# A change to a kernel

A Trainium2 kernel in Tile. Each change is traced through the code before it is run; then its result is given, and at the end why.

## The inputs

From the reference program:

~~~python
D_MODEL = 1024
BATCH = 1
SEQ = 1024
DEPTH = 4
N_MIXERS = 3
EPS = 1e-6
N_GLA = (DEPTH + 2) // 3
N_SGU = (DEPTH + 1) // 3
N_FOX = DEPTH // 3
GLA_HEADS = 4
GLA_DK = D_MODEL // (2 * GLA_HEADS)
GLA_DV = D_MODEL // GLA_HEADS
GLA_KD = GLA_HEADS * GLA_DK
GLA_VD = GLA_HEADS * GLA_DV
GLA_RANK = 16
GLA_NORMALIZER = 16.0
GLA_CHUNK = 64
GLA_IN = 2 * GLA_KD + 2 * GLA_VD + GLA_RANK
SGU_WIDTH = D_MODEL
SGU_GROUPS = 4
SGU_GDIM = SGU_WIDTH // SGU_GROUPS
SGU_CHUNK = 128
SGU_IN = 3 * SGU_WIDTH
FOX_HEADS = 16
FOX_DH = 64
FOX_AD = FOX_HEADS * FOX_DH
FOX_BLOCK = 128
FOX_IN = 4 * FOX_AD + FOX_HEADS
FORGET_BIAS_INIT = 2.0
kernel_name = "hybrid_gla_sgu_fox_trunk"
_drawn_inputs = setup_inputs
def setup_inputs(seed: int = 0) -> dict:
    key = jax.random.key(seed)
    ks = jax.random.split(key, 32)
    D = D_MODEL
    nrm = lambda k, shape, s: jax.random.normal(k, shape, jnp.float32) * s
    return {
        "x": nrm(ks[0], (BATCH, SEQ, D), 1.0),
        "c": nrm(ks[1], (BATCH, D), 1.0),
        "norm_pre_g": 1.0 + nrm(ks[2], (DEPTH, D), 0.1),
        "norm_post_g": 1.0 + nrm(ks[3], (DEPTH, D), 0.1),
        "w_mod": nrm(ks[4], (DEPTH, D, 3 * D), D ** -0.5),
        "b_mod": nrm(ks[5], (DEPTH, 3 * D), 0.01),
        "gla_w_in": nrm(ks[6], (N_GLA, D, GLA_IN), D ** -0.5),
        "gla_w_a2": nrm(ks[7], (N_GLA, GLA_RANK, GLA_KD), GLA_RANK ** -0.5),
        "gla_b_a": nrm(ks[8], (N_GLA, GLA_KD), 0.1),
        "gla_g_head": 1.0 + nrm(ks[9], (N_GLA, GLA_HEADS, GLA_DV), 0.1),
        "gla_w_out": nrm(ks[10], (N_GLA, GLA_VD, D), GLA_VD ** -0.5),
        "sgu_w_in": nrm(ks[11], (N_SGU, D, SGU_IN), D ** -0.5),
        "sgu_ln_g": 1.0 + nrm(ks[12], (N_SGU, SGU_WIDTH), 0.1),
        "sgu_ln_b": nrm(ks[13], (N_SGU, SGU_WIDTH), 0.1),
        "sgu_w_s": nrm(ks[14], (N_SGU, SGU_GROUPS, SGU_CHUNK, SGU_CHUNK), SGU_CHUNK ** -0.5),
        "sgu_b_s": 1.0 + nrm(ks[15], (N_SGU, SGU_GROUPS, SGU_CHUNK), 0.1),
        "sgu_w_out": nrm(ks[16], (N_SGU, SGU_WIDTH, D), SGU_WIDTH ** -0.5),
        "fox_w_in": nrm(ks[17], (N_FOX, D, FOX_IN), D ** -0.5),
        "fox_b_f": FORGET_BIAS_INIT + nrm(ks[18], (N_FOX, FOX_HEADS), 0.1),
        "fox_g_q": 1.0 + nrm(ks[19], (N_FOX, FOX_DH), 0.1),
        "fox_g_k": 1.0 + nrm(ks[20], (N_FOX, FOX_DH), 0.1),
        "fox_w_out": nrm(ks[21], (N_FOX, FOX_AD, D), FOX_AD ** -0.5),
    }
def setup_inputs(seed=0):
    import zlib
    import numpy as np
    out = dict(_drawn_inputs(seed))
    spreads = {}
    factors = {'fox_b_f': 25.896, 'fox_g_q': 2.889, 'fox_g_k': 2.991}
    for name, (base, spread) in spreads.items():
        noise = np.random.default_rng([zlib.crc32(name.encode()), seed]).standard_normal(out[name].shape)
        drawn = base * np.exp(spread * noise) if base else spread * noise
        out[name] = __import__('jax').numpy.asarray(drawn.astype(out[name].dtype))
    for name, factor in factors.items():
        out[name] = (out[name] * factor).astype(out[name].dtype)
    return out
~~~

## The kernel

This version passes the check below. Parts that the changes do not touch are left out, as marked.

~~~python
from contextlib import ExitStack
import concourse.bass as bass
import concourse.tile as tile
from concourse import mybir
from concourse.masks import make_identity
from concourse._compat import with_exitstack
F32 = mybir.dt.float32
F32R = mybir.dt.float32r
U32 = mybir.dt.uint32
AF = mybir.ActivationFunctionType
ALU = mybir.AluOpType
AX = mybir.AxisListType
P = 128
SEQ = 1024
D = 1024
NT = SEQ // P
KT = D // P
EPS = 1e-6
BIG = 1.0e30
GLA_H, GLA_DK, GLA_DV = 4, 128, 256
LEVELS = (64, 32, 16, 8, 4, 2, 1)
FOX_H, FOX_DH = 16, 64
class Trunk:
    def __init__(self, ctx, tc, a, out, layers):
        self.tc, self.nc, self.a, self.out, self.layers = tc, tc.nc, a, out, layers
        PS = bass.MemoryType.PSUM
        pool = lambda name, bufs, **kw: ctx.enter_context(tc.tile_pool(name=name, bufs=bufs, **kw))
# ... lines 28 to 30 left out
        self.sp = pool("sp", 29)
        self.tp = pool("tp", 2)
        self.mp = pool("mp", 4)
        self.pj = pool("pj", 3, space=PS)
        self.pm = pool("pm", 3, space=PS)
        self.pb = pool("pb", 2, space=PS)
        self.dp = pool("dp", 1, space=bass.MemoryType.DRAM)
        self.n = 0
        self.bg = []
        self.wseq, self.wdone, self.wnext = [], [], 0
        self.filler, self.pace, self.due = [], 1, 0
    def nm(self, s):
        self.n += 1
        return f"{s}_{self.n}"
    def s2(self, shape, dt=F32):
        return self.sp.tile([P] + shape, dt, tag="s2", name=self.nm("s2"))
    def s2f(self, shape, dt=F32):
        return self.sp.tile([P] + shape, dt, tag="s2", name=self.nm("s2"))
    def small(self, shape, dt=F32, tag="sm", bufs=None):
        return self.mp.tile([P] + shape, dt, tag=tag, name=self.nm(tag), bufs=bufs)
    def ps(self, tag="pj"):
        p = {"pj": self.pj, "pm": self.pm, "pb": self.pb}[tag]
        return p.tile([P, 512], F32, tag=tag, name=self.nm(tag))
    def setup(self):
        nc, cp, a = self.nc, self.cp, self.a
        self.ident = cp.tile([P, P], F32, name="ident")
        make_identity(nc, self.ident)
        self.ones = cp.tile([P, P], F32, name="ones")
        nc.vector.memset(self.ones, 1.0)
        self.half = cp.tile([P, 8], F32, name="neghalf")
        nc.vector.memset(self.half, -0.5)
        self.junk = cp.tile([P, 256], mybir.dt.bfloat16, name="junk")
        L = a["norm_pre_g"].shape[0]
        rows = cp.tile([P, P], F32, name="rows")
# ... lines 65 to 67 left out
        def put(key, ap, cnt):
            nonlocal n
            nc.sync.dma_start(out=rows[n:n + cnt, 0:ap.shape[1]], in_=ap)
            self.vcol[key] = n
            n += cnt
# ... lines 73 to 84 left out
        pt = self.ps("pm")
        nc.tensor.transpose(pt[:, 0:P], rows, self.ident)
        self.vec = cp.tile([P, P], F32, name="vec")
        nc.vector.tensor_copy(self.vec, pt[:, 0:P])
        c0 = self.vcol["c"]
        th = cp.tile([P, KT], F32, name="cth")
        nc.scalar.activation(th, self.vec[:, c0:c0 + KT], AF.Tanh, scale=0.5)
        nc.vector.scalar_tensor_tensor(th, th, 1.0, self.vec[:, c0:c0 + KT], op0=ALU.add, op1=ALU.mult)
        self.cond = cp.tile([P, KT], F32, name="cond")
        nc.vector.tensor_scalar(self.cond, th, 0.5, None, op0=ALU.mult)
        g0 = self.vcol["ghead"]
        self.ghalf = cp.tile([P, 16], F32, name="ghalf")
        nc.vector.tensor_scalar(self.ghalf, self.vec[:, g0:g0 + 16], 0.5, None, op0=ALU.mult)
        self.lmask = cp.tile([P, len(LEVELS), P], U32, name="lmask")
        self.upper = cp.tile([P, P], F32, name="upper")
# ... lines 100 to 110 left out
        for li in range(len(LEVELS)):
            nc.vector.tensor_tensor(self.lmask[:, li, :], same[li], same[li + 1], op=ALU.subtract)
        self.cmix = [cp.tile([P, 2, P], F32, name=f"cmix{i}") for i in range(2)]
        self.turn = 0
        for t in self.cmix:
            nc.gpsimd.memset(t, 0.0)
        self.hTh = self.hp.tile([P, KT, SEQ], F32R, name="hTh")
        self.hTl = self.hp.tile([P, KT, SEQ], F32R, name="hTl")
        self.xd = [self.dp.tile([SEQ, D], F32, name=f"xd{i}") for i in range(max(1, len(self.layers) - 1))]
        self.yd = [self.dp.tile([SEQ, D], F32, name=f"yd{i}") for i in range(len(self.layers))]
# ... lines 121 to 123 left out
    def mod_pieces(self, l, cols, eng, wide=False):
        nc, a = self.nc, self.a
        if cols[0] < 4:
            self.G[l] = self.cp.tile([P, KT], F32, name=f"G{l}")
            self.SH[l] = self.cp.tile([P, KT], F32, name=f"SH{l}")
        else:
            self.gg[l] = self.cp.tile([P, D], F32, tag="gg", name=f"gg{l}", bufs=1)
        G, SH, gg = self.G[l], self.SH[l], self.gg[l]
        pieces = []
        def col(j):
            st = {}
            def begin():
                acc = self.sp.tile([P, 512], F32, tag="md", name=self.nm("md"), bufs=3)
                nc.gpsimd.memset(acc, 0.0)
                nc.sync.dma_start(out=acc[0:1, :], in_=a["b_mod"][l:l + 1, j * 512:(j + 1) * 512])
                st["acc"] = acc
            def step(kp):
                w = [self.s2([512]) if wide else self.sp.tile([P, 512], F32, tag="md", name=self.nm("md"), bufs=3)
                     for _ in range(2)]
                for i in range(2):
                    kt = 2 * kp + i
                    nc.sync.dma_start(out=w[i], in_=a["w_mod"][l, kt * P:(kt + 1) * P, j * 512:(j + 1) * 512])
                    e = eng[j % len(eng)]
                    e.scalar_tensor_tensor(st["acc"], w[i], self.cond[:, kt:kt + 1], st["acc"],
                                           op0=ALU.mult, op1=ALU.add)
# ... lines 149 to 151 left out
                    pt = self.ps("pm")
# ... lines 153 to 166 left out
                    pt = self.ps("pm")
# ... lines 168 to 174 left out
        return pieces
    def background(self, n):
        for _ in range(min(n, len(self.bg))):
            self.bg.pop(0)()
    def load_w(self, srcs):
        nc = self.nc
        ncol = sum(s.shape[1] for s in srcs)
        parts = []
        for p4 in range(2):
            raw = self.wp.tile([P, 4, ncol], F32, tag="wraw", name=self.nm("wraw"), bufs=2)
# ... lines 185 to 190 left out
            hi = self.wp.tile([P, 4, ncol], F32R, tag="whl", name=self.nm("whi"))
            lo = self.wp.tile([P, 4, ncol], F32R, tag="whl", name=self.nm("wlo"))
# ... lines 193 to 195 left out
        return lambda kt: (parts[kt // 4][0][:, kt % 4, :], parts[kt // 4][1][:, kt % 4, :])
    def plan(self, srcs):
        self.wseq.append(srcs)
    def getw(self):
        while len(self.wdone) < min(self.wnext + 2, len(self.wseq)):
            self.wdone.append(self.load_w(self.wseq[len(self.wdone)]))
        w = self.wdone[self.wnext]
        self.wnext += 1
        return w
    def mm3(self, ps, lh, ll, rh, rl, first, last):
        nc = self.nc
        nc.tensor.matmul(ps, lh, rh, start=first, stop=False)
        nc.tensor.matmul(ps, lh, rl, start=False, stop=False)
        nc.tensor.matmul(ps, ll, rh, start=False, stop=last)
    def proj_tok(self, w, t, ncol, c0=0):
        ps = self.ps("pj")
        ts = slice(t * P, (t + 1) * P)
        for kt in range(KT):
            wh, wl = w(kt)
            self.mm3(ps[:, 0:ncol], self.hTh[:, kt, ts], self.hTl[:, kt, ts],
                     wh[:, c0:c0 + ncol], wl[:, c0:c0 + ncol], kt == 0, kt == KT - 1)
        return ps
    def tick(self):
        self.due += self.pace
        while self.due >= 1:
            self.due -= 1
            self.step()
    def step(self):
        while self.filler and next(self.filler[0], self) is self:
            self.filler.pop(0)
    def drain(self):
        while self.filler:
            self.step()
        self.due = 0
    def fill(self, gen, pace=1):
        self.filler.append(gen)
        self.pace = pace
    def proj_feat(self, w, c0, hf, between=None):
        ps = self.ps("pj")
        ts = slice(hf * 512, (hf + 1) * 512)
        for kt in range(KT):
            wh, wl = w(kt)
            self.mm3(ps, wh[:, c0:c0 + P], wl[:, c0:c0 + P], self.hTh[:, kt, ts], self.hTl[:, kt, ts],
                     kt == 0, kt == KT - 1)
            if between is not None and kt == 3:
                between()
        return ps
    def rsq(self, ss, n, scale, bias=EPS):
        nc = self.nc
        r = self.small([n], tag=f"r{n}")
        nc.gpsimd.tensor_scalar(r, ss, scale, bias, op0=ALU.mult, op1=ALU.add)
        nc.gpsimd.tensor_tensor(r, r, self.half[:, 0:1].to_broadcast([P, n]) if n > 8 else self.half[:, 0:n], op=ALU.pow)
        return r
    def entry_n(self, xt):
        nc = self.nc
        ss = self.small([1], tag="ss1")
        xn = self.tp.tile([P, D], F32, tag="x", name=self.nm("xn"), bufs=4)
        nc.scalar.activation(xn, xt, AF.Square, accum_out=ss)
        r = self.rsq(ss, 1, 1.0 / D)
        nc.vector.tensor_scalar(xn, xt, r, None, op0=ALU.mult)
        return xn
    def entry_a(self, xn):
        nc = self.nc
        pts = []
        for k4 in range(2):
            pt = self.ps("pm")
            for i in range(4):
                kt = k4 * 4 + i
                nc.tensor.transpose(pt[:, i * P:(i + 1) * P], xn[:, kt * P:(kt + 1) * P], self.ident)
            pts.append(pt)
        return pts
    def entry_b(self, l, t, k4, src, h32):
        nc = self.nc
        G, SH = self.G[l], self.SH[l]
        ks, ts = slice(k4 * 4, (k4 + 1) * 4), slice(t * P, (t + 1) * P)
        for i in range(4):
            kt = k4 * 4 + i
            if i < 2:
                nc.vector.tensor_scalar(h32[:, i, :], src[:, i * P:(i + 1) * P], G[:, kt:kt + 1], SH[:, kt:kt + 1],
                                        op0=ALU.mult, op1=ALU.add)
            else:
                nc.scalar.activation(h32[:, i, :], src[:, i * P:(i + 1) * P], AF.Identity, scale=G[:, kt:kt + 1],
                                     bias=SH[:, kt:kt + 1])
        hi = self.hTh[:, ks, ts]
        nc.scalar.copy(hi, h32)
        e = nc.vector if k4 else nc.gpsimd
        e.tensor_tensor(self.hTl[:, ks, ts], h32, hi.bitcast(F32), op=ALU.subtract)
    def entry(self, l, t, xn):
        for k4, pt in enumerate(self.entry_a(xn)):
            self.entry_b(l, t, k4, pt, self.s2([4, P]))
    def plan_out(self, w_out):
        for _ in range(2):
            for cb in range(4):
                self.plan([w_out[:, cb * 256:(cb + 1) * 256]])
    def out_proj(self, li, l, x_src):
        nc = self.nc
        nxt = self.layers[li + 1] if li + 1 < len(self.layers) else None
        for hf in range(2):
            o = [[self.s2([512]) for _ in range(2)] for _ in range(4)]
            ss = [self.small([4], tag="so4", bufs=8) for _ in range(4)]
            for cb in range(4):
                w = self.getw()
                for t in range(4):
                    ps = self.proj_tok(w, hf * 4 + t, 256)
                    with self.tc.high_priority():
                        nc.vector.tensor_tensor(o[t][cb // 2][:, (cb % 2) * 256:(cb % 2) * 256 + 256], ps[:, 0:256],
                                                self.gg[l][:, cb * 256:(cb + 1) * 256], op=ALU.mult)
                        nc.scalar.activation(self.junk, ps[:, 0:256], AF.Square, accum_out=ss[t][:, cb:cb + 1])
                    self.tick()
                self.background(1)
            self.drain()
            self.fill(self.post(li, nxt, hf, o, ss, x_src))
        if nxt is None:
            self.drain()
    def post(self, li, nxt, hf, o, ss, x_src):
        nc = self.nc
        dst = self.out if nxt is None else self.xd[li]
        def load(t):
            xt = self.tp.tile([P, D], F32, tag="x", name=self.nm("x"), bufs=4)
            nc.sync.dma_start(out=xt, in_=x_src[(hf * 4 + t) * P:(hf * 4 + t + 1) * P, :])
            return xt
        def head(t, xt):
            tt = hf * 4 + t
            s1 = self.small([1], tag="ss1")
            nc.vector.reduce_sum(s1, ss[t], axis=AX.X)
            r = self.rsq(s1, 1, 1.0 / D)
            for c in range(2):
                cs = slice(c * 512, (c + 1) * 512)
                nc.vector.scalar_tensor_tensor(xt[:, cs], o[t][c], r, xt[:, cs], op0=ALU.mult, op1=ALU.add)
            nc.sync.dma_start(out=dst[tt * P:(tt + 1) * P, :], in_=xt)
            return None if nxt is None else self.entry_n(xt)
        def tail(t, xn):
            if nxt is not None:
                self.entry(nxt, hf * 4 + t, xn)
        xt = [load(0), load(1)]
        prev = None
        for t in range(4):
            xn = head(t, xt[t])
            if t < 2:
                xt.append(load(t + 2))
            yield
            if prev is not None:
                tail(t - 1, prev)
                yield
            prev = xn
        tail(3, prev)
        yield
    def split_feat(self, li, hf, kept, kts=range(KT)):
        nc = self.nc
        ts = slice(hf * 512, (hf + 1) * 512)
        for kt in kts:
            if kt in kept:
                y = kept[kt][hf]
            else:
                y = self.s2([512])
                nc.sync.dma_start(out=y, in_=self.yd[li][kt * P:(kt + 1) * P, ts])
            nc.scalar.copy(self.hTh[:, kt, ts], y)
            e = nc.vector if kt % 2 else nc.gpsimd
            e.tensor_tensor(self.hTl[:, kt, ts], y, self.hTh[:, kt, ts].bitcast(F32), op=ALU.subtract)
            yield
    def split_tok(self, li, t, kept, yscale):
        nc = self.nc
        ts = slice(t * P, (t + 1) * P)
        ya, yb = self.s2([512]), self.s2([256])
        nc.sync.dma_start(out=ya, in_=self.yd[li][ts, 0:512])
        nc.sync.dma_start(out=yb, in_=self.yd[li][ts, 512:768])
        for k4 in range(2):
            pt = self.ps("pm")
# ... lines 364 to 378 left out
    def gla(self, li, l, x_src):
        nc, a = self.nc, self.a
        j = l // 3
        w_in, w_out = a["gla_w_in"][j], a["gla_w_out"][j]
        QO, KO, VO, ZO, AO = 0, 512, 1024, 2048, 3072
        R = 16
# ... lines 385 to 393 left out
        q, k, v, b, o, r = {}, {}, {}, {}, {}, {}
        def plan_v(h):
            self.plan([w_in[:, VO + h * 256:VO + (h + 1) * 256]] + ([w_in[:, AO:AO + R]] if h == 0 else []))
        def plan_qk(h):
            self.plan([w_in[:, QO + h * P:QO + (h + 1) * P], w_in[:, KO + h * P:KO + (h + 1) * P]])
        def plan_z(h):
            self.plan([w_in[:, ZO + h * 256:ZO + (h + 1) * 256]])
        def do_v(h, w, hf):
            ncol = 256 + R if h == 0 else 256
            if h == 0:
                al = self.small([4, R], tag="al")
            for t in range(hf * 4, hf * 4 + 4):
                ps = self.proj_tok(w, t, ncol)
                if t % 2 == 0:
                    v[h, t // 2] = self.s2([2, 256])
                with self.tc.high_priority():
                    nc.scalar.copy(v[h, t // 2][:, t % 2, :], ps[:, 0:256])
                if h == 0:
                    nc.vector.tensor_copy(al[:, t % 4, :], ps[:, 256:256 + R])
                self.tick()
            if h == 0:
                pt = self.ps("pm")
                for t in range(4):
                    nc.tensor.transpose(pt[0:R, t * P:(t + 1) * P], al[:, t, :], self.ident)
                nc.scalar.copy(alT[hf][0:R], pt[0:R, :])
                nc.vector.tensor_tensor(alT[hf][32:32 + R], pt[0:R, :], alT[hf][0:R].bitcast(F32), op=ALU.subtract)
                nc.scalar.copy(alT[hf][64:64 + R], pt[0:R, :])
        def do_qk(h, w, hf):
            qk = self.tp.tile([P, 2, 512], F32, tag="x", name=self.nm("qk"), bufs=4)
            q[h, hf], k[h, hf] = qk[:, 0, :], qk[:, 1, :]
            ps = self.proj_feat(w, 0, hf, self.tick)
            with self.tc.high_priority():
                nc.scalar.activation(q[h, hf], ps, AF.Copy, scale=GLA_DK ** -0.5)
            self.tick()
            ps = self.proj_feat(w, P, hf, self.tick)
            with self.tc.high_priority():
                nc.vector.tensor_copy(k[h, hf], ps)
            self.tick()
# ... lines 432 to 435 left out
                ps = self.ps("pm")
# ... lines 437 to 449 left out
        IS = 1.0 / 16.0
        yscale = self.ghalf[:, j * 8:j * 8 + 8]
        state = {}
        def mix(h, hf):
# ... lines 454 to 487 left out
            lps = {}
            def scores(n, et):
                if n % 2 == 0:
                    lps[0] = self.ps("pb").rearrange("p (l i t) -> p l i t", l=2, t=P)
                lp = lps[0]
                for i in range(2):
                    nc.tensor.matmul(lp[:, n % 2, i, :], et[:, i * P:(i + 1) * P], et[:, (i + 2) * P:(i + 3) * P],
                                     start=True, stop=True)
                for i in range(2):
                    nc.vector.copy_predicated(cm[:, i, :], self.lmask[:, n, :], lp[:, n % 2, i, :])
            ets = {}
            LAG = 3
# ... lines 500 to 503 left out
                    pa = self.ps("pm")
# ... lines 505 to 509 left out
                    pt = self.ps("pm")
# ... lines 511 to 520 left out
            pt = self.ps("pm")
# ... lines 522 to 527 left out
            for c in range(4):
# ... lines 529 to 531 left out
                if cg < NT - 1:
                    pu = self.ps("pm")
                    nc.tensor.matmul(pu[:, 0:256], keT[:, c, :], vt, start=True, stop=True)
                    sn = self.tp.tile([P, 256], F32, tag="st", name=self.nm("st"), bufs=2)
# ... lines 536 to 540 left out
                po = self.ps("pm")
# ... lines 542 to 569 left out
        order = [("v", 1), ("qk", 1), ("v", 2), ("qk", 2), ("z", 0), ("v", 3), ("qk", 3), ("z", 1), ("z", 2), ("z", 3)]
        plan_v(0)
        plan_qk(0)
        for kind, h in order:
            {"v": plan_v, "qk": plan_qk, "z": plan_z}[kind](h)
        self.plan_out(w_out)
        def steps():
            for h in range(GLA_H):
                for hf in range(2):
                    yield from mix(h, hf)
        wv, wq = self.getw(), self.getw()
        for hf in range(2):
# ... lines 582 to 586 left out
        for kind, h in order:
# ... lines 588 to 601 left out
    def sgu(self, li, l, x_src):
        nc, a = self.nc, self.a
        j = l // 3
        w_in, w_out = a["sgu_w_in"][j], a["sgu_w_out"][j]
        v = [[None, None] for _ in range(NT)]
        st = [self.small([2, 6], tag="bn", bufs=NT) for _ in range(NT)]
        def do_v(g, w, t):
            ps = self.proj_tok(w, t, 256)
            if g % 2 == 0:
                v[t][g // 2] = self.s2([512])
            nc.scalar.activation(v[t][g // 2][:, (g % 2) * 256:(g % 2) * 256 + 256], ps[:, 0:256], AF.Gelu_apprx_tanh)
            if g % 2 == 1:
                nc.vector.bn_stats(st[t][:, g // 2, :], v[t][g // 2])
            self.tick()
        def norm(t):
            mv = self.small([2], tag="mv")
            nc.vector.bn_aggr(mv, st[t])
            r = self.rsq(mv[:, 1:2], 1, 1.0)
            for c in range(2):
                nc.vector.tensor_scalar(v[t][c], v[t][c], mv[:, 0:1], r, op0=ALU.subtract, op1=ALU.mult)
                nc.gpsimd.tensor_tensor(v[t][c], v[t][c], lg[c], op=ALU.mult)
                nc.gpsimd.tensor_tensor(v[t][c], v[t][c], lb[c], op=ALU.add)
# ... lines 624 to 631 left out
        for hf in range(2):
# ... lines 633 to 641 left out
        pt = self.ps("pm")
# ... lines 643 to 660 left out
        for g in range(4):
# ... lines 662 to 672 left out
                    pm = self.ps("pb")
# ... lines 674 to 681 left out
            if g == 3:
                kept = {6: y[0], 7: y[1]}
                self.fill(self.split_feat(li, 0, kept), 4)
            self.zgate(li, self.getw(), g, y, g == 3)
            self.background(2)
        self.drain()
        self.fill(self.split_feat(li, 1, kept), 1)
        self.out_proj(li, l, x_src)
    def zgate(self, li, w, g, y, keep):
        nc = self.nc
        for hf in range(2):
            for fb in range(2):
                ps = self.proj_feat(w, fb * P, hf)
                th = self.s2([512])
                with self.tc.high_priority():
                    self.silu2(th, ps)
                yt = y[fb][hf]
                nc.vector.scalar_tensor_tensor(yt, yt, 0.5, th, op0=ALU.mult, op1=ALU.mult)
                if not keep:
                    f0 = g * 256 + fb * P
                    nc.sync.dma_start(out=self.yd[li][f0:f0 + P, hf * 512:(hf + 1) * 512], in_=yt)
                elif hf:
                    self.tick()
    def fox(self, li, l, x_src):
        nc, a = self.nc, self.a
        j = l // 3
        w_in, w_out = a["fox_w_in"][j], a["fox_w_out"][j]
        AD = FOX_H * FOX_DH
        nfd = self.dp.tile([FOX_H, SEQ], F32, name=f"nf{l}")
        nfT = [self.s2([512])[0:FOX_H] for _ in range(2)]
        mneg = self.cp.tile([P, P], F32, name=f"mneg{l}")
        nc.gpsimd.memset(mneg, 0.0)
        nc.gpsimd.affine_select(out=mneg, in_=mneg, pattern=[[-1, P]], compare_op=ALU.is_ge, fill=-BIG,
                                base=0, channel_multiplier=1)
        gq = self.small([1], tag="gq", bufs=1)
        nc.vector.tensor_scalar(gq, self.vec[:, self.vcol["gq"]:self.vcol["gq"] + 1], FOX_DH ** -0.5, None, op0=ALU.mult)
        gk = self.vec[:, self.vcol["gk"]:self.vcol["gk"] + 1]
        bf = self.vec[0:FOX_H, self.vcol["bf"]:self.vcol["bf"] + 1]
        def forget(hf, al):
            pt = self.ps("pm")
            for t in range(4):
                nc.tensor.transpose(pt[0:FOX_H, t * P:(t + 1) * P], al[:, t, :], self.ident)
            f = pt[0:FOX_H, :]
            t1, mn = self.s2([512])[0:FOX_H], self.s2([512])[0:FOX_H]
            nc.scalar.activation(t1, f, AF.Abs, bias=bf)
            nc.vector.tensor_scalar(mn, f, bf, 0.0, op0=ALU.add, op1=ALU.min)
            nc.scalar.activation(t1, t1, AF.Exp, scale=-1.0)
            nc.scalar.activation(t1, t1, AF.Ln, bias=1.0)
            nc.vector.tensor_tensor(t1, t1, mn, op=ALU.subtract)
            for c in range(4):
                c0 = c * P
                init = nfT[hf][:, c0 - 1:c0] if c else (nfT[0][:, 511:512] if hf else 0.0)
                nc.vector.tensor_tensor_scan(nfT[hf][:, c0:c0 + P], self.ones[0:FOX_H], t1[:, c0:c0 + P], init,
                                             op0=ALU.mult, op1=ALU.add)
            nc.sync.dma_start(out=nfd[:, hf * 512:(hf + 1) * 512], in_=nfT[hf])
        def raw(w, hf, ncol=256, al=None):
            r = []
            for t in range(hf * 4, hf * 4 + 4):
                ps = self.proj_tok(w, t, ncol)
                if t % 2 == 0:
                    r.append(self.s2([2, 256]))
                with self.tc.high_priority():
                    nc.scalar.copy(r[-1][:, t % 2, :], ps[:, 0:256])
                if al is not None:
                    nc.vector.tensor_copy(al[:, t % 4, :], ps[:, 256:272])
                self.tick()
            return r
        def do_v(g, w, hf):
            al = self.small([4, 16], tag="al") if g == 0 else None
            r = raw(w, hf, 272 if g == 0 else 256, al)
            if g == 0:
                forget(hf, al)
            return r
        def do_qk(w, hf):
            r = raw(w, hf)
            ss = self.small([4, 4], tag="ssq")
            for i in range(2):
                sq = self.s2([2, 256])
                nc.gpsimd.tensor_tensor(sq, r[i], r[i], op=ALU.mult)
                nc.vector.reduce_sum(ss[:, 2 * i:2 * i + 2, :], sq.rearrange("p i (h d) -> p i h d", d=FOX_DH), axis=AX.X)
            rs = self.rsq(ss.rearrange("p t h -> p (t h)"), 16, 1.0 / FOX_DH).rearrange("p (t h) -> p t h", h=4)
            for i in range(2):
                rv = r[i].rearrange("p i (h d) -> p i h d", d=FOX_DH)
                nc.vector.tensor_tensor(rv, rv, rs[:, 2 * i:2 * i + 2, :].unsqueeze(3).to_broadcast([P, 2, 4, FOX_DH]),
                                        op=ALU.mult)
            return r
        own, oth = (slice(0, 64), slice(64, P)), (slice(64, P), slice(0, 64))
        def flip(src, c0, hf, scale):
            pt = self.ps("pm")
            for t in range(4):
                nc.tensor.transpose(pt[:, t * P:(t + 1) * P], src[hf * 2 + t // 2][:, t % 2, c0:c0 + P], self.ident)
            hi = [self.s2([512], F32R) for _ in range(2)]
            for i in range(2):
                nc.scalar.activation(hi[i][own[i]], pt[own[i]], AF.Copy, scale=scale[own[i]])
            return pt, hi
        def flip_q(src, hf):
            pt, hi = flip(src, 0, hf, gq)
            lo = self.s2([512], F32R)
            for i in range(2):
                nc.vector.scalar_tensor_tensor(lo[own[i]], pt[own[i]], gq[own[i]], hi[i][own[i]].bitcast(F32),
                                               op0=ALU.mult, op1=ALU.subtract)
                nc.vector.tensor_copy(hi[i][oth[i]], hi[i][own[i]].bitcast(F32))
            return hi + [lo]
        def flip_k(src, hf):
            pt, hi = flip(src, P, hf, gk)
            for i in range(2):
                nc.vector.scalar_tensor_tensor(hi[i][oth[i]], pt[own[i]], gk[own[i]], hi[i][own[i]].bitcast(F32),
                                               op0=ALU.mult, op1=ALU.subtract)
            return hi
        def attn(pr, qk, v, y):
            ks, nf = [], []
            vc = (pr % 2) * P
            for hb in range(2):
                nh = []
                for c in range(2):
                    n1 = self.s2([512])
                    nc.sync.dma_start(out=n1, in_=nfd[2 * pr + hb:2 * pr + hb + 1, c * 512:(c + 1) * 512].partition_broadcast(P))
                    nh.append(n1)
                nf.append(nh)
            for ib in range(NT):
                if ib % 4 == 0:
                    ks.append(flip_k(qk, ib // 4))
                    qs = flip_q(qk, ib // 4)
                n = ib * P
                qc = slice((ib % 4) * P, (ib % 4 + 1) * P)
                pts = []
                for hb in range(2):
                    p = self.tp.tile([P, D], F32, tag="x", name=self.nm("p"), bufs=4)
                    m = self.small([3], tag="mx")
                    db = self.small([P], tag="db")
                    nc.gpsimd.tensor_tensor(db, nf[hb][ib // 4][:, qc], mneg, op=ALU.add)
                    nm = 0
                    for c in range((n + P + 511) // 512):
                        w = min(512, n + P - c * 512)
                        sp = self.ps("pb")
                        nc.tensor.matmul(sp[:, 0:w], qs[hb][:, qc], ks[c][hb][:, 0:w], start=True, stop=False)
                        nc.tensor.matmul(sp[:, 0:w], qs[2][own[hb], qc], ks[c][hb][own[hb], 0:w], start=False, stop=True)
                        d0 = w if c * 512 + w < n + P else w - P
                        if d0 > 0:
                            nc.vector.tensor_tensor_reduce(p[:, c * 512:c * 512 + d0], sp[:, 0:d0], nf[hb][c][:, 0:d0],
                                                           op0=ALU.add, op1=ALU.max, scale=1.0, scalar=-3.0e38,
                                                           accum_out=m[:, nm:nm + 1])
                            nm += 1
                        if d0 < w:
                            nc.vector.tensor_tensor_reduce(p[:, n:n + P], sp[:, d0:w], db, op0=ALU.add, op1=ALU.max,
                                                           scale=1.0, scalar=-3.0e38, accum_out=m[:, nm:nm + 1])
                            nm += 1
                    ng = self.small([1], tag="ng")
                    nc.vector.tensor_reduce(ng, m[:, 0:nm], axis=AX.X, op=ALU.max, negate=True)
                    ls = self.small([2], tag="ls")
                    nc.scalar.activation(p[:, 0:n + P], p[:, 0:n + P], AF.Exp, bias=ng, accum_out=ls[:, 0:1])
                    nc.vector.reciprocal(ls[:, 1:2], ls[:, 0:1])
                    nc.gpsimd.tensor_scalar(p[:, 0:n + P], p[:, 0:n + P], ls[:, 1:2], 0.0, op0=ALU.mult, op1=ALU.add)
                    ph = []
                    for c in range((n + P + 511) // 512):
                        nb = min(4, ib + 1 - c * 4)
                        pt = self.ps("pm")
                        for b in range(nb):
                            nc.tensor.transpose(pt[:, b * P:(b + 1) * P], p[:, (c * 4 + b) * P:(c * 4 + b + 1) * P], self.ident)
                        ptt = self.s2([512])
                        if c == 0 or hb == 0:
                            nc.scalar.copy(ptt[:, 0:nb * P], pt[:, 0:nb * P])
                        else:
                            nc.vector.tensor_copy(ptt[:, 0:nb * P], pt[:, 0:nb * P])
                        ph.append(ptt)
                    pts.append(ph)
                po = self.ps("pm")
                for jb in range(ib + 1):
                    for hb in range(2):
                        nc.tensor.matmul(po[own[hb], 0:P], v[jb // 2][:, jb % 2, vc + hb * 64:vc + hb * 64 + 64],
                                         pts[hb][jb // 4][:, (jb % 4) * P:(jb % 4 + 1) * P], start=jb == 0, stop=jb == ib)
                nc.vector.tensor_copy(y[ib // 4][:, qc], po[:, 0:P])
        def plan_v(g):
            self.plan([w_in[:, 2 * AD + g * 256:2 * AD + (g + 1) * 256]] + ([w_in[:, 4 * AD:4 * AD + 16]] if g == 0 else []))
        def plan_qk(p):
            self.plan([w_in[:, p * P:(p + 1) * P], w_in[:, AD + p * P:AD + (p + 1) * P]])
        def plan_z(g):
            self.plan([w_in[:, 3 * AD + g * 256:3 * AD + (g + 1) * 256]])
        NP = FOX_H // 2
        plan_v(0)
        plan_qk(0)
        for p in range(NP):
            if p + 1 < NP:
                if p % 2:
                    plan_v((p + 1) // 2)
                plan_qk(p + 1)
            if p % 2:
                plan_z(p // 2)
        self.plan_out(w_out)
        wv, wq = self.getw(), self.getw()
        v, qk = [], []
        for hf in range(2):
            v += do_v(0, wv, hf)
            qk += do_qk(wq, hf)
            self.drain()
        for p in range(NP):
            if p % 2 == 0:
                y = {0: [self.s2([512]) for _ in range(2)], 1: [self.s2([512]) for _ in range(2)]}
            if p + 1 < NP:
                if p % 2:
                    w = self.getw()
                    v2 = do_v((p + 1) // 2, w, 0) + do_v((p + 1) // 2, w, 1)
                w = self.getw()
                qk2 = do_qk(w, 0) + do_qk(w, 1)
                self.background(3)
            attn(p, qk, v, y[p % 2])
            if p % 2:
                self.zgate(li, self.getw(), p // 2, y, p == NP - 1)
                v = v2
            qk = qk2
        kept = {6: y[0], 7: y[1]}
        self.fill(self.split_feat(li, 0, kept))
        self.drain()
        self.fill(self.split_feat(li, 1, kept))
        self.out_proj(li, l, x_src)
    def silu2(self, dst, ps):
        nc = self.nc
        nc.scalar.activation(dst, ps, AF.Tanh, scale=0.5)
        nc.vector.scalar_tensor_tensor(dst, dst, 1.0, ps, op0=ALU.add, op1=ALU.mult)
    def run(self):
        nc = self.nc
        self.setup()
        x = self.a["x"][0]
        l0 = self.layers[0]
        xts, raw = {}, []
        def load_x(t):
            xts[t] = self.tp.tile([P, D], F32, tag="x", name=self.nm("x"), bufs=4)
            nc.sync.dma_start(out=xts[t], in_=x[t * P:(t + 1) * P, :])
        def first(t):
            row = []
            for pt in self.entry_a(self.entry_n(xts[t])):
                r = self.s2([4, P])
                nc.scalar.copy(r.rearrange("p k t -> p (k t)"), pt)
                row.append(r)
            raw.append(row)
        for t in range(3):
            load_x(t)
        for pc in self.mod_pieces(l0, (0, 2, 1, 3), [nc.vector], True):
            pc()
        for t in range(NT):
            if t >= 3:
                load_x(t)
            first(t)
            for k4 in range(2):
                r = raw[t][k4]
                self.entry_b(l0, t, k4, r.rearrange("p k t -> p (k t)"), r)
        src = x
        for li, l in enumerate(self.layers):
            self.bg += self.mod_pieces(l, range(4, 6), [nc.vector])
            if li + 1 < len(self.layers):
                self.bg += self.mod_pieces(self.layers[li + 1], range(4), [nc.vector])
            getattr(self, ("gla", "sgu", "fox")[l % 3])(li, l, src)
            if li < len(self.xd):
                src = self.xd[li]
@with_exitstack
def trunk(ctx, tc, a, out, layers=(0, 1, 2, 3)):
    Trunk(ctx, tc, a, out, layers).run()
_INS = ["x", "c", "norm_pre_g", "norm_post_g", "w_mod", "b_mod", "gla_w_in", "gla_w_a2", "gla_b_a", "gla_g_head",
        "gla_w_out", "sgu_w_in", "sgu_ln_g", "sgu_ln_b", "sgu_w_s", "sgu_b_s", "sgu_w_out", "fox_w_in", "fox_b_f",
        "fox_g_q", "fox_g_k", "fox_w_out"]
def kernel(**inputs):
    import numpy as _np
    import concourse.bacc as _bacc
    from concourse.bass_utils import run_bass_kernel_spmd as _run
    nc = _bacc.Bacc("TRN2", target_bir_lowering=False, num_devices=1)
    arrays, a = {}, {}
    for name in _INS:
        v = _np.ascontiguousarray(inputs[name])
        arrays[f"in_{name}"] = v
        a[name] = nc.dram_tensor(f"in_{name}", v.shape, mybir.dt.from_np(v.dtype), kind="ExternalInput").ap()
    out = nc.dram_tensor("out_0", (1, SEQ, D), F32, kind="ExternalOutput").ap()
# ... lines 953 to 957 left out
~~~

## The check

Each version is built for the chip and then run in the instruction-level simulator with its race detector on. The run must end, and the outputs must be finite and agree with the reference within bounds. A version can fail by a data race, a semaphore race, a deadlock, NaN or inf, wrong values, a read of memory that it has not written, or a refusal by the build. The simulator fills memory that was never written with NaN and refuses most reads of bytes that still belong to an earlier tile. Tile gives a tile its slot at its first write; tiles of one tag take their slots in the order in which the code first writes them, while other ready work may be reordered; a deadlock over slots is found when the kernel is built.

## Change 1, to the kernel above

~~~diff
--- before.py
+++ after.py
@@ -734,26 +734,29 @@
                 nc.vector.tensor_tensor_scan(nfT[hf][:, c0:c0 + P], self.ones[0:FOX_H], t1[:, c0:c0 + P], init,
                                              op0=ALU.mult, op1=ALU.add)
             nc.sync.dma_start(out=nfd[:, hf * 512:(hf + 1) * 512], in_=nfT[hf])
-        def raw(w, hf, ncol=256, al=None):
-            r = []
-            for t in range(hf * 4, hf * 4 + 4):
-                ps = self.proj_tok(w, t, ncol)
-                if t % 2 == 0:
-                    r.append(self.s2([2, 256]))
-                with self.tc.high_priority():
-                    nc.scalar.copy(r[-1][:, t % 2, :], ps[:, 0:256])
-                if al is not None:
-                    nc.vector.tensor_copy(al[:, t % 4, :], ps[:, 256:272])
-                self.tick()
-            return r
         def do_v(g, w, hf):
             al = self.small([4, 16], tag="al") if g == 0 else None
-            r = raw(w, hf, 272 if g == 0 else 256, al)
+            for pb in range(2):
+                v[2 * g + pb, hf] = self.s2([4, P])
+            for t in range(4):
+                ps = self.proj_tok(w, hf * 4 + t, 272 if g == 0 else 256)
+                with self.tc.high_priority():
+                    nc.scalar.copy(v[2 * g, hf][:, t, :], ps[:, 0:P])
+                    nc.vector.tensor_copy(v[2 * g + 1, hf][:, t, :], ps[:, P:256])
+                if g == 0:
+                    nc.vector.tensor_copy(al[:, t, :], ps[:, 256:272])
+                self.tick()
             if g == 0:
                 forget(hf, al)
-            return r
-        def do_qk(w, hf):
-            r = raw(w, hf)
+        def do_qk(p, w, hf):
+            r = qk[p, hf] = [None, None]
+            for t in range(4):
+                ps = self.proj_tok(w, hf * 4 + t, 256)
+                if t % 2 == 0:
+                    r[t // 2] = self.s2([2, 256])
+                with self.tc.high_priority():
+                    nc.scalar.copy(r[t // 2][:, t % 2, :], ps[:, 0:256])
+                self.tick()
             ss = self.small([4, 4], tag="ssq")
             for i in range(2):
                 sq = self.s2([2, 256])
@@ -764,134 +767,155 @@
                 rv = r[i].rearrange("p i (h d) -> p i h d", d=FOX_DH)
                 nc.vector.tensor_tensor(rv, rv, rs[:, 2 * i:2 * i + 2, :].unsqueeze(3).to_broadcast([P, 2, 4, FOX_DH]),
                                         op=ALU.mult)
-            return r
+        def do_z(p, w):
+            for hf in range(2):
+                ps = self.proj_feat(w, 0, hf, self.tick)
+                y[p, hf] = self.s2([512])
+                with self.tc.high_priority():
+                    self.silu2(y[p, hf], ps)
+                self.tick()
         own, oth = (slice(0, 64), slice(64, P)), (slice(64, P), slice(0, 64))
-        def flip(src, c0, hf, scale):
+        def flip(src, c0, scale):
             pt = self.ps("pm")
             for t in range(4):
-                nc.tensor.transpose(pt[:, t * P:(t + 1) * P], src[hf * 2 + t // 2][:, t % 2, c0:c0 + P], self.ident)
+                nc.tensor.transpose(pt[:, t * P:(t + 1) * P], src[t // 2][:, t % 2, c0:c0 + P], self.ident)
             hi = [self.s2([512], F32R) for _ in range(2)]
             for i in range(2):
                 nc.scalar.activation(hi[i][own[i]], pt[own[i]], AF.Copy, scale=scale[own[i]])
             return pt, hi
-        def flip_q(src, hf):
-            pt, hi = flip(src, 0, hf, gq)
+        def flip_q(src):
+            pt, hi = flip(src, 0, gq)
             lo = self.s2([512], F32R)
             for i in range(2):
                 nc.vector.scalar_tensor_tensor(lo[own[i]], pt[own[i]], gq[own[i]], hi[i][own[i]].bitcast(F32),
                                                op0=ALU.mult, op1=ALU.subtract)
                 nc.vector.tensor_copy(hi[i][oth[i]], hi[i][own[i]].bitcast(F32))
             return hi + [lo]
-        def flip_k(src, hf):
-            pt, hi = flip(src, P, hf, gk)
+        def flip_k(src):
+            pt, hi = flip(src, P, gk)
             for i in range(2):
                 nc.vector.scalar_tensor_tensor(hi[i][oth[i]], pt[own[i]], gk[own[i]], hi[i][own[i]].bitcast(F32),
                                                op0=ALU.mult, op1=ALU.subtract)
             return hi
-        def attn(pr, qk, v, y):
-            ks, nf = [], []
-            vc = (pr % 2) * P
+        ks, qs, nf = {}, {}, {}
+        def prep(p, hf):
             for hb in range(2):
-                nh = []
-                for c in range(2):
-                    n1 = self.s2([512])
-                    nc.sync.dma_start(out=n1, in_=nfd[2 * pr + hb:2 * pr + hb + 1, c * 512:(c + 1) * 512].partition_broadcast(P))
-                    nh.append(n1)
-                nf.append(nh)
-            for ib in range(NT):
-                if ib % 4 == 0:
-                    ks.append(flip_k(qk, ib // 4))
-                    qs = flip_q(qk, ib // 4)
-                n = ib * P
-                qc = slice((ib % 4) * P, (ib % 4 + 1) * P)
-                pts = []
+                nf[p, hf, hb] = self.s2([512])
+                nc.sync.dma_start(out=nf[p, hf, hb],
+                                  in_=nfd[2 * p + hb:2 * p + hb + 1, hf * 512:(hf + 1) * 512].partition_broadcast(P))
+            ks[p, hf] = flip_k(qk[p, hf])
+            qs[p, hf] = flip_q(qk[p, hf])
+        def weigh(p, ib, hb):
+            n = ib * P
+            qc = slice((ib % 4) * P, (ib % 4 + 1) * P)
+            q3 = qs[p, ib // 4]
+            e = self.tp.tile([P, D], F32, tag="x", name=self.nm("p"), bufs=4)
+            m = self.small([3], tag="mx")
+            db = self.small([P], tag="db")
+            nc.gpsimd.tensor_tensor(db, nf[p, ib // 4, hb][:, qc], mneg, op=ALU.add)
+            nm = 0
+            for c in range((n + P + 511) // 512):
+                w = min(512, n + P - c * 512)
+                k2 = ks[p, c][hb]
+                sp = self.ps("pb")
+                nc.tensor.matmul(sp[:, 0:w], q3[hb][:, qc], k2[:, 0:w], start=True, stop=False)
+                nc.tensor.matmul(sp[:, 0:w], q3[2][own[hb], qc], k2[own[hb], 0:w], start=False, stop=True)
+                d0 = w if c * 512 + w < n + P else w - P
+                if d0 > 0:
+                    nc.vector.tensor_tensor_reduce(e[:, c * 512:c * 512 + d0], sp[:, 0:d0], nf[p, c, hb][:, 0:d0],
+                                                   op0=ALU.add, op1=ALU.max, scale=1.0, scalar=-3.0e38,
+                                                   accum_out=m[:, nm:nm + 1])
+                    nm += 1
+                if d0 < w:
+                    nc.vector.tensor_tensor_reduce(e[:, n:n + P], sp[:, d0:w], db, op0=ALU.add, op1=ALU.max,
+                                                   scale=1.0, scalar=-3.0e38, accum_out=m[:, nm:nm + 1])
+                    nm += 1
+            ng = self.small([1], tag="ng")
+            nc.vector.tensor_reduce(ng, m[:, 0:nm], axis=AX.X, op=ALU.max, negate=True)
+            ls = self.small([2], tag="ls")
+            nc.scalar.activation(e[:, 0:n + P], e[:, 0:n + P], AF.Exp, bias=ng, accum_out=ls[:, 0:1])
+            nc.vector.reciprocal(ls[:, 1:2], ls[:, 0:1])
+            nc.gpsimd.tensor_scalar(e[:, 0:n + P], e[:, 0:n + P], ls[:, 1:2], 0.0, op0=ALU.mult, op1=ALU.add)
+            return e
+        def turn(ib, hb, e):
+            r = []
+            for c in range(ib // 4 + 1):
+                nb = min(4, ib + 1 - c * 4)
+                pt = self.ps("pm")
+                for i in range(nb):
+                    nc.tensor.transpose(pt[:, i * P:(i + 1) * P], e[:, (c * 4 + i) * P:(c * 4 + i + 1) * P], self.ident)
+                et = self.s2([512])
+                if c == 0 or hb == 0:
+                    nc.scalar.copy(et[:, 0:nb * P], pt[:, 0:nb * P])
+                else:
+                    nc.vector.tensor_copy(et[:, 0:nb * P], pt[:, 0:nb * P])
+                r.append(et)
+            return r
+        def apply(p, ib, pts):
+            hf, qc = ib // 4, slice((ib % 4) * P, (ib % 4 + 1) * P)
+            po = self.ps("pm")
+            for jb in range(ib + 1):
                 for hb in range(2):
-                    p = self.tp.tile([P, D], F32, tag="x", name=self.nm("p"), bufs=4)
-                    m = self.small([3], tag="mx")
-                    db = self.small([P], tag="db")
-                    nc.gpsimd.tensor_tensor(db, nf[hb][ib // 4][:, qc], mneg, op=ALU.add)
-                    nm = 0
-                    for c in range((n + P + 511) // 512):
-                        w = min(512, n + P - c * 512)
-                        sp = self.ps("pb")
-                        nc.tensor.matmul(sp[:, 0:w], qs[hb][:, qc], ks[c][hb][:, 0:w], start=True, stop=False)
-                        nc.tensor.matmul(sp[:, 0:w], qs[2][own[hb], qc], ks[c][hb][own[hb], 0:w], start=False, stop=True)
-                        d0 = w if c * 512 + w < n + P else w - P
-                        if d0 > 0:
-                            nc.vector.tensor_tensor_reduce(p[:, c * 512:c * 512 + d0], sp[:, 0:d0], nf[hb][c][:, 0:d0],
-                                                           op0=ALU.add, op1=ALU.max, scale=1.0, scalar=-3.0e38,
-                                                           accum_out=m[:, nm:nm + 1])
-                            nm += 1
-                        if d0 < w:
-                            nc.vector.tensor_tensor_reduce(p[:, n:n + P], sp[:, d0:w], db, op0=ALU.add, op1=ALU.max,
-                                                           scale=1.0, scalar=-3.0e38, accum_out=m[:, nm:nm + 1])
-                            nm += 1
-                    ng = self.small([1], tag="ng")
-                    nc.vector.tensor_reduce(ng, m[:, 0:nm], axis=AX.X, op=ALU.max, negate=True)
-                    ls = self.small([2], tag="ls")
-                    nc.scalar.activation(p[:, 0:n + P], p[:, 0:n + P], AF.Exp, bias=ng, accum_out=ls[:, 0:1])
-                    nc.vector.reciprocal(ls[:, 1:2], ls[:, 0:1])
-                    nc.gpsimd.tensor_scalar(p[:, 0:n + P], p[:, 0:n + P], ls[:, 1:2], 0.0, op0=ALU.mult, op1=ALU.add)
-                    ph = []
-                    for c in range((n + P + 511) // 512):
-                        nb = min(4, ib + 1 - c * 4)
-                        pt = self.ps("pm")
-                        for b in range(nb):
-                            nc.tensor.transpose(pt[:, b * P:(b + 1) * P], p[:, (c * 4 + b) * P:(c * 4 + b + 1) * P], self.ident)
-                        ptt = self.s2([512])
-                        if c == 0 or hb == 0:
-                            nc.scalar.copy(ptt[:, 0:nb * P], pt[:, 0:nb * P])
-                        else:
-                            nc.vector.tensor_copy(ptt[:, 0:nb * P], pt[:, 0:nb * P])
-                        ph.append(ptt)
-                    pts.append(ph)
-                po = self.ps("pm")
-                for jb in range(ib + 1):
-                    for hb in range(2):
-                        nc.tensor.matmul(po[own[hb], 0:P], v[jb // 2][:, jb % 2, vc + hb * 64:vc + hb * 64 + 64],
-                                         pts[hb][jb // 4][:, (jb % 4) * P:(jb % 4 + 1) * P], start=jb == 0, stop=jb == ib)
-                nc.vector.tensor_copy(y[ib // 4][:, qc], po[:, 0:P])
-        def plan_v(g):
-            self.plan([w_in[:, 2 * AD + g * 256:2 * AD + (g + 1) * 256]] + ([w_in[:, 4 * AD:4 * AD + 16]] if g == 0 else []))
-        def plan_qk(p):
-            self.plan([w_in[:, p * P:(p + 1) * P], w_in[:, AD + p * P:AD + (p + 1) * P]])
-        def plan_z(g):
-            self.plan([w_in[:, 3 * AD + g * 256:3 * AD + (g + 1) * 256]])
+                    nc.tensor.matmul(po[own[hb], 0:P], v[p, jb // 4][:, jb % 4, hb * 64:hb * 64 + 64],
+                                     pts[hb][jb // 4][:, (jb % 4) * P:(jb % 4 + 1) * P], start=jb == 0, stop=jb == ib)
+            yt = y[p, hf]
+            nc.vector.scalar_tensor_tensor(yt[:, qc], po[:, 0:P], 0.5, yt[:, qc], op0=ALU.mult, op1=ALU.mult)
+            if ib % 4 == 3 and p < NP - 1:
+                nc.sync.dma_start(out=self.yd[li][p * P:(p + 1) * P, hf * 512:(hf + 1) * 512], in_=yt)
+        def steps(units):
+            es, pts = {}, {}
+            for n in range(len(units) + LAG):
+                if n < len(units):
+                    p, ib, hb = units[n]
+                    if hb == 0 and ib % 4 == 0:
+                        prep(p, ib // 4)
+                    es[n] = weigh(p, ib, hb)
+                if n >= LAG:
+                    p, ib, hb = units[n - LAG]
+                    pts[hb] = turn(ib, hb, es.pop(n - LAG))
+                    if hb:
+                        apply(p, ib, pts)
+                yield
+        LAG = 2
         NP = FOX_H // 2
-        plan_v(0)
-        plan_qk(0)
-        for p in range(NP):
-            if p + 1 < NP:
-                if p % 2:
-                    plan_v((p + 1) // 2)
-                plan_qk(p + 1)
-            if p % 2:
-                plan_z(p // 2)
+        block = lambda c0, n: w_in[:, c0:c0 + n]
+        plans = {"v": lambda g: [block(2 * AD + g * 256, 256)] + ([block(4 * AD, 16)] if g == 0 else []),
+                 "qk": lambda p: [block(p * P, P), block(AD + p * P, P)],
+                 "z": lambda p: [block(3 * AD + p * P, P)]}
+        order = [("z", 0)]
+        for p in range(1, NP):
+            if p % 2 == 0:
+                order.append(("v", p // 2))
+            order += [("qk", p), ("z", p)]
+        for kind, i in [("v", 0), ("qk", 0)] + order:
+            self.plan(plans[kind](i))
         self.plan_out(w_out)
+        v, qk, y = {}, {}, {}
         wv, wq = self.getw(), self.getw()
-        v, qk = [], []
         for hf in range(2):
-            v += do_v(0, wv, hf)
-            qk += do_qk(wq, hf)
+            do_v(0, wv, hf)
+            do_qk(0, wq, hf)
             self.drain()
-        for p in range(NP):
-            if p % 2 == 0:
-                y = {0: [self.s2([512]) for _ in range(2)], 1: [self.s2([512]) for _ in range(2)]}
-            if p + 1 < NP:
-                if p % 2:
-                    w = self.getw()
-                    v2 = do_v((p + 1) // 2, w, 0) + do_v((p + 1) // 2, w, 1)
-                w = self.getw()
-                qk2 = do_qk(w, 0) + do_qk(w, 1)
-                self.background(3)
-            attn(p, qk, v, y[p % 2])
-            if p % 2:
-                self.zgate(li, self.getw(), p // 2, y, p == NP - 1)
-                v = v2
-            qk = qk2
-        kept = {6: y[0], 7: y[1]}
-        self.fill(self.split_feat(li, 0, kept))
+        units = [(p, ib, hb) for p in range(NP) for ib in range(NT) for hb in range(2)]
+        cut = len(units) - NT
+        for kind, i in order:
+            w = self.getw()
+            if kind == "z":
+                do_z(i, w)
+                if i == 0:
+                    self.fill(steps(units[:cut]), 16 / 12 - 1e-6)
+            else:
+                if kind == "v" or i % 2:
+                    self.pace = (0.8 if kind == "v" else 16 / 12) - 1e-6
+                for hf in range(2):
+                    (do_v if kind == "v" else do_qk)(i, w, hf)
+            self.background(1)
+        kept = {KT - 1: [y[NP - 1, 0], y[NP - 1, 1]]}
+        self.fill(self.split_feat(li, 0, kept, range(KT - 1)))
         self.drain()
+        for _ in self.split_feat(li, 0, kept, (KT - 1,)):
+            pass
+        self.fill(steps(units[cut:]), 1.4)
         self.fill(self.split_feat(li, 1, kept))
         self.out_proj(li, l, x_src)
     def silu2(self, dst, ps):
~~~

### Trace

1. The diff, in its order.
- `raw` goes. `do_v` now writes `v[2g+pb, hf]` as two `s2([4, P])` tiles, by ScalarE and VectorE from one `pj` bank.
- `do_qk(p, w, hf)` fills `qk[p, hf]`. New `do_z` writes `y[p, hf]` through `silu2`.
- `flip*` lose the `hf` argument. `attn` becomes `prep`, `weigh`, `turn`, `apply` (tags `x`, `mx`, `db`, `pb`, `pm`, `s2`) and the generator `steps` with LAG 2.
- z weights are now 128 columns per pair. A new `order` list holds the plans.
- Attention runs through `fill`/`tick`. `background(3)` in seven trips becomes `background(1)` per entry of `order`.
- The tail: 120 units before `out_proj`, 8 inside it. `kept` holds only key 7.

2. Do `getw` results match the plans? Planned: v0, qk0, z0, qk1, z1, v1, qk2, z2 and so on, then eight output blocks. `wv, wq` take the first two, and the loop walks the same `order`. They match.

3. Does attention run ahead of its operands? At `fill`, `due` is 0, since earlier ticks had pace 1. An odd pair gives 8 + 4 ticks at 16/12 − 1e-6, so 15 steps after pair 1. An even pair that has a v block gives 20 ticks at 0.8, so 31 steps after pair 2. After pair k the count is 16k − 1. Unit 16, the first of pair 1, is step 17 of the count and comes after qk1 and z1. Unit 112 comes only in `self.drain()`. Every `qk[p, hf]`, `v[p, hf]` and `y[p, hf]` is therefore written before `prep` or `apply` reads it.

4. Does `s2` (29 slots) overflow? At the start of group 2: v[0] and v[1] 4, ks 4, the second-half qs 3, nf 4, y[0,1] 1, one half's pts 2, qk[1] 4, y[1] 2, making 24; the new first-half v tiles make 26. The next step's `weigh` ends ks, qs and nf before `turn` takes more.
 Mid-group, after unit 8 of pair 1: v 6, ks 4, qs 3, nf 4, y 1, qk[2] 4 give 22. Two `sq` tiles make 24. With both y[2] tiles and four pts the sum is at most 28. Group 3 begins at 26 plus one `r`, 27. In `out_proj`: y 1, v 2, ks 2, nf 2, qk 2 and o 8 give 17; `prep` adds 7 and releases 2; four pts give 26. It fits.

5. Is tag `x` short with 4 buffers? `weigh` n holds a new tile while n−1 and n−2 wait for `turn`, so three are live. The previous layer's `post` ends by `self.drain()` before the first `weigh`, and the next `post` begins only after the `drain` in `out_proj`. That closes it.

6. Are the new operands legal? `apply` has one PSUM input `po` and SBUF `yt`; `silu2` has one PSUM input. The `po` groups lie on partitions 0–63 and 64–127. The Trainium skill, PSUM page, says groups in different quadrants of a bank are independent, so the two `start` flags do not clear each other. The GpSimd operations touch only SBUF tiles.

7. Are the values the same? The old gate was `yt * 0.5 * silu2`; now `po * 0.5 * y`, with `y` from `silu2`. Pair p owns features 128p to 128p+127 in v, z and `yd`. `split_feat(li, 0, kept, range(KT - 1))` reads `yd` rows of pairs 0–6, all stored at `ib % 4 == 3`. Block 7 uses `y[7, 0]`, complete at unit 119, which lies within the 120. Its half 1 is split after the last 8 units, since `step` works on `filler[0]`. The 1.4 pace is overwritten by the next `fill`, but `drain` ends the queue before half 1 of `out_proj`.

8. Is the background modulation finished in time? `run` adds the pieces of columns 4 and 5 of this layer, then columns 0–3 of the next. Only `background` pops them; `drain` does not.
 `order` has one z0 entry, three v entries and fourteen qk and z entries: 18 pops. `out_proj` adds one pop after each of four `cb` in half 0: 22 before half 1. The former code popped 7 × 3 + 4 = 25 at the same place.

9. How many pieces are there? `step(kp)` takes `kt = 2 * kp + i` for two i, so eight k-tiles need four steps per column, and six columns need 24. The lines that pack steps into pieces are left out. With a piece per step, 24 lies under the former 25 and over the new 22. A separate `begin` piece would make 30, which 25 would not have covered, so `begin` must share a piece in that form. Coarser packing cannot be excluded from the printed lines.

10. What reads the missing part? After `self.fill(self.post(li, nxt, hf, o, ss, x_src))` for half 0, pace is 1 and `due` 0. In half 1, `cb` 0, the ticks give `head(0)`, `head(1)`, then `tail(0)`. `tail(0)` calls `entry`, whose `entry_b` reads `G[:, kt:kt + 1]` and `SH[:, kt:kt + 1]` for all eight kt of layer 3.
 Pieces 23 and 24, the last two steps of column 3, come after `cb` 0 and `cb` 1. That read is emitted ahead of the writer of one half of G or SH. Tile orders accesses as traced, so no dependency can put the later write first. The bytes read were never written for that layer: `G{l}` is a fresh `cp` tile per layer.

11. Is this layer's own `gg` ready? It needs columns 4 and 5, eight pieces at one per step, and 18 are popped before `out_proj`. Ready.

12. Weighing. Order, slots, banks and values close at steps 2 to 7. The one open fault is the background budget, lowered from 25 to 22 before the first `tail` of half 0. With one piece per `step` it is met on every schedule, as a read of unwritten modulation columns, before any NaN reaches an output. The packing is not printed, so a pass remains possible. The forecast is a read of memory that was never written.

Verdict before the run: it reads memory that it has not written, or goes out of bounds (chance of passing: 33 in 100).

### Result

The version read memory that it had not written, or went out of bounds.

~~~text
RuntimeError: Attempt to read data for sbuf tensor G3_9449 (id: 974) accessed memory that's uninitialized
~~~

## Trying a fix

Steps 8 to 10 found this fault. `G3_9449` is the layer-3 `G` tile that `entry_b` reads through `tail(0)` in the second half of fox's `out_proj`. The loop's 18 pops plus 4 make 22, against 25 before; a repair must restore that budget.

~~~diff
--- before.py
+++ after.py
@@ -910,5 +910,5 @@
                 for hf in range(2):
                     (do_v if kind == "v" else do_qk)(i, w, hf)
-            self.background(1)
+            self.background(2)
         kept = {KT - 1: [y[NP - 1, 0], y[NP - 1, 1]]}
         self.fill(self.split_feat(li, 0, kept, range(KT - 1)))
~~~

Two pops in each of 18 entries give 36 before `out_proj` and 40 before its second half, above the 25 that sufficed in the passing kernel, so all of `G3` and `SH3` is traced before `tail(0)`. Non-wide pieces take `md` and `pm` tiles, and their weight tiles take no `s2` slot, so the tightest total likely stays. Earlier pieces only shift the schedule. What remains is a race or wrong value in the regrouped attention that the read hid; a pass is likely. Chance of passing: 88 in 100.

The patched version passed the check.

The run confirms that doubling the pops cures the read of `G3`, and shows no fault in the regrouped attention under this check; the patched version was not run on a chip. The 36 and the 40 are upper limits, since `background` stops at the end of `self.bg`. That the tightest `s2` total stays is partly a guess at left-out lines. The patch gives up the wider spread of the pieces over the pairs. More pops in `out_proj`, before its `self.fill`, are another place.

## Why change 1 failed

The rule comes from the message and the code: the bytes of a tile that an instruction such as those of `entry_b` reads must be written, in traced order, before that read, and Tile can add no wait on a writer that is still queued in `self.bg`. The previous kernel was protected only by its 25 pops; no line emptied the queue.

A chip would be harmed too (not run): the layer's input would be scaled by whatever bytes lay there.

The trace in hindsight. The forecast was right, and steps 8 to 10 decided it. The recounts hold: 18 entries in `order`, 16k − 1 attention steps after pair k, `cut` 120, and 17, then 22, then 26 slots in the tail.

Step 9 was a guess from left-out lines: 24 pieces is not confirmed. The result shows that 22 pops left at least part of `G3` unwritten, and the passing kernel shows that 25 were enough. The message also picks G from step 10's "G or SH". The doubt in step 12, that coarser packing might let it pass, is settled against a pass. The patched version passed with no change but the number of pops, which bears out steps 2 to 7 under this check.

To carry over. When a change restructures a loop that also pops a queue of deferred work, recount the pops made before the first reader of that work's result, and check whether any line empties the queue there.
